# A change to a kernel

A Trainium2 kernel in raw Bass. Each change is traced through the code before it is run; then its result is given, and at the end why.

## The inputs

From the reference program:

~~~python
D_MODEL = 1024
BATCH = 1
SEQ = 256
DEPTH = 1
HEAD_DIM = 128
DSA_HEADS = 4
MOBA_HEADS = 4
IDX_HEADS = 8
IDX_DIM = 64
DSA_TOPK_MAX = 256
MOBA_BLOCK = 256
MOBA_TOPK = 3
D_FF = -(-8 * D_MODEL // 768) * 256
ROPE_THETA = 10000.0
EPS = 1e-6
NEG = -1e30
DSA_Q_BLOCK = 128
MOBA_Q_BLOCK = 32
DSA_W = DSA_HEADS * HEAD_DIM
MOBA_W = MOBA_HEADS * HEAD_DIM
IN_SIZES = (DSA_W, DSA_W, DSA_W, IDX_HEADS * IDX_DIM, IDX_DIM, IDX_HEADS,
            MOBA_W, MOBA_W, MOBA_W, D_MODEL, D_MODEL)
IN_W = sum(IN_SIZES)
N_MOD = 6
DEPTH_2 = 2
N_A_LAYERS = DEPTH_2 // 2
N_B_LAYERS = DEPTH_2 - N_A_LAYERS
D_FF_2 = 2816
CONV_WIDTH = 3
N_HEADS = 16
HEAD_DIM_2 = D_MODEL // N_HEADS
N_KV_GROUPS = 4
HEADS_PER_GROUP = N_HEADS // N_KV_GROUPS
CMP_BLOCK = 32
CMP_STRIDE = 16
CMP_HIDDEN = 4 * HEAD_DIM_2
SEL_BLOCK = 64
N_SELECT = 16
WINDOW = 512
N_BRANCH = 3
N_KV_SLOTS = 6
QUERY_CHUNK = 32
FORCE_SCORE = 1e9
MASK_SCORE = -1e30
_drawn_inputs = setup_inputs
def setup_inputs(seed=0):
    out = dict(first_inputs(seed))
    for name, value in second_inputs(seed + 1).items():
        if name != "x":
            out[name + "_2"] = value
    return out
def setup_inputs(seed=0):
    import zlib
    import numpy as np
    out = dict(_drawn_inputs(seed))
    spreads = {}
    factors = {'g_mix_norm': 3.996,
     'g_ffn_norm': 2.802,
     'g_q_dsa': 8.0,
     'g_k_dsa': 8.0,
     'g_q_moba': 8.0,
     'g_k_moba': 8.0,
     'ffn_norm_2': 4.331,
     'kv_norm_2': 8.0,
     'cmp_pos_2': 3.219,
     'cmp_b1_2': 61.434,
     'k_norm_2': 8.0,
     'q_norm_2': 8.0}
    for name, (base, spread) in spreads.items():
        noise = np.random.default_rng([zlib.crc32(name.encode()), seed]).standard_normal(out[name].shape)
        drawn = base * np.exp(spread * noise) if base else spread * noise
        out[name] = __import__('jax').numpy.asarray(drawn.astype(out[name].dtype))
    for name, factor in factors.items():
        out[name] = (out[name] * factor).astype(out[name].dtype)
    return out
~~~

## The kernel

This version passes the check below. Parts that the changes do not touch are left out, as marked.

~~~python
from contextlib import ExitStack
import numpy as np
import concourse.bass as bass
from concourse import mybir
ALU = mybir.AluOpType
ACT = mybir.ActivationFunctionType
F32 = mybir.dt.float32
F32R = mybir.dt.float32r
BF16 = mybir.dt.bfloat16
AX = mybir.AxisListType
P = 128
T = 256
TT = T // P
D = 1024
KT = D // P
FF = 2816
GC = 256
NJ = FF // GC
UNIT = 2048
RING = 3
EARLY = 6
EARLY_MODS = (2, 0, 3)
SIDE_MODS = (4, 5, 6)
SIDE = 2
LATE_MODS = (9, 10, 11)
LATE_AT = 100
LATE_BUFFER = (0, 1, 0, 1, 2, 3)
FIRST_PAIR = (2, 1, 2, 1, 2)
HD = 128
NH = 4
IH, ID = 8, 64
TOPK = 64
NQ, DH, NG = 16, 64, 4
CB, CS = 32, 16
NC = (T - CB) // CS + 1
EPS = 1e-6
NEG = -1e30
TAKEN = -3e38
HI_SCALE = (IH ** -0.5) * (ID ** -0.5)
C_ID, C_SEL, C_COSH, C_SINH = 0, 128, 256, 512
C_COSI, C_SINI, C_MASK, C_CM, C_CV, C_END = 768, 896, 1024, 1280, 1312, 1344
# ... lines 42 to 61 left out
NSA_STEPS = [(g, qt) for g in range(NG) for qt in range(TT)]
def nsa_units(step):
    return [(br, kt) for br in range(2) for kt in range(NSA_STEPS[step][1] + 1)]
THIRD = {("bb", 1): -1, ("qg", 1): -2}
def pair_no(pi):
    return 2 if pi < 0 else pi % 2
def slot_step(c):
    return [step for step in range(len(NSA_STEPS)) for _ in nsa_units(step)][c]
def make_plan():
    plan, units = [], []
    def add(kind, **a):
        item = dict(a, kind=kind)
        plan.append(item)
        return item
    def lin(stage, chunk, parts, before_evac=()):
        for part in range(parts):
            add("lin", stage=stage, chunk=chunk, part=part, parts=parts, unit=len(units))
            units.append((stage, chunk, part))
        plan.extend(before_evac)
        add("evac", stage=stage, chunk=chunk)
    def tgroup(stage, n, **a):
        return [dict(a, kind="tp", stage=stage, g=g) for g in range(n)]
    def ffn(f, stage, norm, then=None):
        body = add("ffn", f=f, stage=stage, norm=norm, unit=len(units) - 2)
        for j in range(NJ + 1):
            if 0 < j < NJ:
                units.extend([(stage, j, 0), (stage, j, 1)])
            if j > 0:
                units.append((stage + "_d", j - 1, 0))
        for q in range(4):
            if q == 3 and then:
                plan.extend(tgroup("norm", 2, norm=then))
            add("dn", of=body, q=q)
    def norm_rest(n):
        plan.extend(tgroup("norm", 4, norm=n)[2:])
        add("square")
    def begin_glu(stage, norm, pair=0, inside=None, frees=None):
        u = len(units)
        units.extend([(stage, 0, 0), (stage, 0, 1)])
        add("gu", unit=u, sub=0, pair=pair, frees=frees)
        norm_rest(norm) if inside is None else plan.extend(inside)
        add("gu", unit=u, sub=1, pair=pair)
    def lin_out(stage, then, inside=()):
        part(stage, 0, 0, 2, inside=inside)
        part(stage, 0, 1, 2)
        plan.extend(evac(stage, 0))
        add("lin", stage=stage, chunk=1, part=0, parts=2, unit=len(units))
        units.append((stage, 1, 0))
        by_token_tile(stage, 1, 1, 2, between=tgroup("norm", 2, norm=then))
    def nsa_attention():
        pairs = 2 * len(NSA_STEPS)
        def pair(i):
            a = [dict(kind="nexp", pair=i)] if i >= 0 else []
            a += [dict(kind="nscale", pair=i - 1)] if i >= 1 else []
            return a + [dict(kind=kind, pair=i + 1) for kind in ("nq", "nmax") if i + 1 < pairs]
        def pn(step):
            unit = sum(len(nsa_units(i)) for i in range(step))
            return [dict(kind="tp", stage="pn", g=0, c=unit + n_, step=step, br=br, kt=kt, last=(br, kt) == nsa_units(step)[-1])
                    for n_, (br, kt) in enumerate(nsa_units(step))]
        def one(kind, **a):
            return [dict(a, kind=kind)]
        def pc(tt):
            return one("tp", stage="pc", g=0, c=tt, tt=tt)
        part("gn", 0, 0, 1, [evac("gn"), tgroup("qn", 2, c=0), one("then split", unit=len(units) - 1), one("tp", stage="gnt", g=0)])
        part("qg", 1, 0, 2, inside=[one("nsa", c=0) + pair(-1), pair(0)])
        part("qg", 1, 1, 2, [pn(0), evac("qg", 1)], [pair(1), pair(2)], held=True)
        plan.extend(pair(3) + tgroup("qn", 2, c=1) + one("qss"))
        plan.extend(pair(4) + one("csq") + pn(1))
        plan.extend(pair(5) + one("nsa", c=1) + one("cs", tt=0))
        plan.extend(pair(6) + one("cse", tt=0) + one("cs2", tt=0) + one("cs", tt=1) + hold(5, 5) + pn(2))
        plan.extend(pair(7) + pc(0) + one("cse", tt=1) + one("cs2", tt=1) + one("nv", step=0))
        plan.extend(pair(8) + hold(4, 5) + pc(1) + one("nv", step=1) + one("nout", step=0) + pn(3))
        plan.extend(pair(9) + one("nv", step=2) + one("nout", step=1))
        plan.extend(pair(10) + one("nv", step=3) + pn(4) + one("nout", step=2))
        plan.extend(pair(11) + one("nout", step=3) + one("nv", step=4))
        plan.extend(pair(12) + pn(5) + one("nout", step=4))
        plan.extend(pair(13) + one("nv", step=5))
        plan.extend(pair(14) + pn(6) + one("nout", step=5))
        part("wo", 0, 0, 2, [pair(15), one("nv", step=6)], held=True)
        early = one("then split", unit=len(units) + 2 - RING)
        part("wo", 1, 0, 2, inside=[one("nscale", pair=15) + one("nout", step=6) + early, pn(7)], held=True)
        plan.extend(one("nv", step=7) + one("nout", step=7))
        add("then split", unit=len(units) + 2 - RING)
        part("wo", 0, 1, 2, [evac("wo", 0)])
        by_token_tile("wo", 1, 1, 2, between=tgroup("norm", 2, norm=8))
    def norm(n, plain):
        if plain:
            plan.extend(tgroup("norm", 4, norm=n))
            add("square")
        else:
            add("square")
            add("scale_x", norm=n)
            plan.extend(tgroup("normf", 4, norm=n))
    def attention(items):
        steps = []
        for i in range(len(items) + 2):
            s = []
            if i < len(items):
                s += [dict(items[i], kind="qk"), dict(items[i], kind="sm")]
            if 1 <= i <= len(items):
                s.append(dict(items[i - 1], kind="tp", stage="p", g=0))
            if i >= 2:
                s.append(dict(items[i - 2], kind="pv"))
            steps.append(s)
        return steps
    def by_token_tile(stage, chunk, number, parts, between=(), behind=(), last=False):
        u = len(units)
        units.append((stage, chunk, number))
        for tt in range(TT):
            add("lin", stage=stage, chunk=chunk, part=number, parts=parts, unit=u, sub=tt, subs=TT, by_tt=True)
            add("evac", stage=stage, chunk=chunk, tt=tt)
            if tt == 0:
                plan.extend(between)
        plan.extend(behind)
        if not last:
            add("then split", unit=u)
    def part(stage, chunk, number, parts, after=(), inside=(), held=False, pieces=False):
        subs = len(inside) if inside else 1
        for q in range(subs):
            add("lin", stage=stage, chunk=chunk, part=number, parts=parts, unit=len(units), sub=q, subs=subs)
            if inside:
                plan.extend(inside[q])
            if pieces:
                add("then piece", unit=len(units) - 1, q=q)
        units.append((stage, chunk, number))
        for a in after:
            plan.extend(a)
        if not held:
            add("then split", unit=len(units) - 1)
    def kvt(c, n):
        return [dict(kind="tp", stage="kvt", g=g, c=c) for g in range(n)]
    def evac(stage, chunk=0):
        return [dict(kind="evac", stage=stage, chunk=chunk)]
    def hold(times, at):
        return [dict(kind="hold", times=times, at=at)]
    def mod(m, half):
        return [dict(kind="mod", m=m, half=half)]
    def mod_load(m):
        return mod(m, 0) + mod(m, 1)
    def mod_row(m, half):
        return [dict(kind="tp", stage="mrow", g=m, c=half)]
    def mod_rows(m):
        return mod_row(m, 0) + mod_row(m, 1)
    def mod_row2(m):
        return [dict(kind="tp", stage="mrow2", g=m)]
    def mod_sum(m):
        return [dict(kind="tp", stage="mod", g=m)]
    def topk(tt, piece):
        return [dict(kind="topk", tt=tt, piece=piece)]
    def spread(steps, parts):
        n = 4 * parts
        quarters = [sum(steps[k * len(steps) // n:(k + 1) * len(steps) // n], []) for k in range(n)]
        return [quarters[4 * p_:4 * p_ + 4] for p_ in range(parts)]
# ... lines 215 to 221 left out
    plan.extend(mod_rows(2) + xt[:2] + mod_sum(2) + xt[2:] + mod_rows(0) + mod_sum(0) + mod_a[:1])
    add("then split", unit=-RING)
    plan.extend(xh[:2] + mod_load(3) + mod_load(1) + mod_rows(3))
    part("qi", 0, 0, 2, [mod_sum(1), [dict(kind="warm", times=10)], mod_a[1:], [dict(kind="then split", unit=1 - RING)], xh[2:]],
         [mod_sum(3) + mod_row(1, 0), mod_row(1, 1)])
    part("qi", 0, 1, 2, [evac("qi"), mod(4, 0)])
    part("ki", 0, 0, 1, [mod_row(4, 0), evac("ki"), mod(4, 1)])
    part("qb", 0, 0, 2, [mod_row(4, 1), [dict(kind="kir")], mod(5, 0)], [[dict(kind="tp", stage="kiu", g=0)], []])
    part("qb", 0, 1, 2, [mod_sum(4), tgroup("qi", 2), tgroup("ki", 1), mod_row(5, 0), evac("qb"), mod(5, 1)])
    part("kb", 0, 0, 2, [mod_row(5, 1), mod(6, 0)])
    part("kb", 0, 1, 2, [mod_sum(5), tgroup("qb", 2), mod_row(6, 0), evac("kb"), mod(6, 1)], [index[0], [], index[1], index[2]])
    rot = [[dict(kind="rot", tt=tt)] for tt in range(TT)] + [[dict(kind="rot scale")]]
    part("vb", 0, 0, 2, [mod_row(6, 1)], [[], index[3], index[4], index[5] + rot[0]])
    part("vb", 0, 1, 2, [mod_sum(6), evac("vb")], [rot[1], index[6], index[7], rot[2]])
    steps = attention([dict(b="moba", h=h, tt=tt) for h in range(NH) for tt in range(TT)])
    inside = spread(steps, 4)
    part("ga", 0, 0, 2, [topk(0, 0)], [tgroup("kb", 2) + inside[0][0]] + inside[0][1:])
    part("ga", 0, 1, 2, [evac("ga"), topk(0, 1)], inside[1])
    part("ga", 1, 0, 2, [topk(0, 2)], inside[2])
    part("ga", 1, 1, 2, [evac("ga", 1), topk(0, 3), mod(7, 0)], inside[3])
    part("qa", 0, 0, 2, [mod_row(7, 0), mod(7, 1), topk(1, 0)])
    part("qa", 0, 1, 2, [mod_row(7, 1), evac("qa"), mod(8, 0)])
    part("ka", 0, 0, 2, [mod_sum(7), mod_row(8, 0), mod(8, 1), topk(1, 1)])
    part("ka", 0, 1, 2, [tgroup("qa", 2), mod_row(8, 1), evac("ka")])
    part("va", 0, 0, 2, [mod_sum(8), topk(1, 2), topk(1, 3)])
    part("va", 0, 1, 2, [tgroup("ka", 2), evac("va")], held=True)
    steps = attention([dict(b="dsa", h=h, tt=tt) for h in range(NH) for tt in range(TT)])
    inside = spread(steps, 3)
    part("gb", 0, 0, 2, [], inside[0], held=True, pieces=True)
    part("gb", 0, 1, 2, [evac("gb")], inside[1], held=True, pieces=True)
    part("gb", 1, 0, 2, [tgroup("o", 4)[:2]], inside[2], pieces=True)
    part("gb", 1, 1, 2, [evac("gb", 1), tgroup("o", 4)[2:]])
    add("sigmoid")
    part("bb", 0, 0, 1, [mod_load(9)])
    part("ba", 0, 0, 1, [evac("bb", 0)])
    part("bb", 1, 0, 1, [mod_row2(9), evac("ba", 0), mod_sum(9), evac("bb", 1), tgroup("merged", 4)[:2]])
    add("mod_a", norm=1, half=0)
    by_token_tile("ba", 1, 0, 1, behind=mod_load(10))
    part("out1", 0, 0, 2, [mod_load(11)], [tgroup("merged", 4)[2:], []])
    part("out1", 0, 1, 2, [evac("out1", 0)])
    part("out1", 1, 0, 2)
    by_token_tile("out1", 1, 1, 2, last=True)
    add("square")
    add("scale_x", norm=1)
    plan.extend(mod_row2(10) + mod_row2(11) + mod_sum(10) + mod_sum(11))
    plan.extend(tgroup("normf", 4, norm=1)[:2] + hold(3, 4))
    begin_glu("f0", 1, FIRST_PAIR[0], tgroup("normf", 4, norm=1)[2:])
    add("then split", unit=len(units) - 3)
    ffn(0, "f0", 1, then=2)
    begin_glu("f1", 2, FIRST_PAIR[1], frees=3)
    ffn(1, "f1", 2, then=3)
    begin_glu("cv", 3)
    conv = [[dict(kind="conv", g=g)] for g in range(4)]
    glu_t = [dict(kind="gt", j=j) for j in range(4)]
    add("then split", unit=len(units) - 2)
    add("gp", j=0, half=1, unit=len(units) - 1)
    for j in range(1, 4):
# ... lines 279 to 286 left out
    part("cb", 1, 0, 2)
    plan.extend(tgroup("cb", 4)[:2])
    by_token_tile("cb", 1, 1, 2)
    lin_out("co", 4, [tgroup("cb", 4)[2:], []])
    begin_glu("f2", 4, FIRST_PAIR[2])
    ffn(2, "f2", 4, then=5)
    part("kv", 0, 0, 2, inside=[tgroup("norm", 4, norm=5)[2:] + [dict(kind="square")], []])
    part("kv", 0, 1, 2)
    plan.extend(evac("kv", 0))
    part("kv", 1, 0, 2)
    part("kv", 1, 1, 2, [kvt(0, 4), evac("kv", 1)])
    part("kv", 2, 0, 2)
    part("kv", 2, 1, 2, [evac("kv", 2)], [tgroup("norm", 4, norm=6)[:2], []])
    begin_glu("f3", 6, FIRST_PAIR[3], tgroup("norm", 4, norm=6)[2:] + [dict(kind="square")])
    ffn(3, "f3", 6, then=7)
    add("xp", unit=len(units) - 1)
    part("cm", 0, 0, 2, [tgroup("norm", 4, norm=7)[2:]])
    part("cm", 0, 1, 2, [evac("cm", 0)])
    part("cm", 1, 0, 2)
    part("cm", 1, 1, 2, [evac("cm", 1)], [[dict(kind="tp", stage="hc", g=0, c=0)], []])
    part("qg", 0, 0, 2, [[dict(kind="square")]], [[dict(kind="cmp", s=0)], [dict(kind="tp", stage="hc", g=0, c=1)],
                                                  [dict(kind="tp", stage="kc", g=0)], [dict(kind="cmp", s=1)]])
    part("qg", 0, 1, 2, [evac("qg", 0)], held=True)
    nsa_attention()
    begin_glu("f4", 8, FIRST_PAIR[4])
    ffn(4, "f4", 8)
    full, s = [], 0
    def split(upto):
        nonlocal s
        while s <= upto and s < len(units):
            full.append(dict(kind="split", unit=s))
            s += 1
    for item in plan:
        if item["kind"] == "then split":
            split(item["unit"] + RING)
            continue
        if item["kind"] == "then piece":
            u = item["unit"] + RING
            if item["q"] == 0:
# ... lines 326 to 330 left out
        if item["kind"] == "lin" and "sub" not in item:
            split(item["unit"] + RING)
        if item["kind"] == "gp":
            split(item["unit"] + RING)
        if item["kind"] == "ffn":
            n = 3 * NJ
# ... lines 337 to 339 left out
    def number(key, n=1):
        count[key] = count.get(key, 0) + n
        return count[key] - n
    raw, issue = {}, []
    unit_raw, pair_after, pi_of = {}, {}, {}
    def transfer(*entry):
        if entry[0] == "mod" and entry[1] in LATE_MODS:
            r = -LATE_AT - number("late")
        elif entry[0] == "mod" and entry[1] in SIDE_MODS:
            r = -1 - number("side")
        else:
            r = number("early") if entry[0] == "mod" and entry[1] in EARLY_MODS else EARLY + number("ring")
        raw[r] = entry
        issue.append(r)
        return r
    last_p = None
    for item in full:
        k = item["kind"]
        item["n"] = number("kind " + k)
        if k == "split" or (k == "piece" and item["q"] == 0):
            unit_raw[item["unit"]] = transfer("unit", item["unit"])
        if k == "mod":
            item["raw"] = transfer("mod", item["m"], item["half"])
        if k == "lin" and item["part"] == 0 and item.get("sub", 0) == 0:
            if (item["stage"], item["chunk"]) in (("cm", 0), ("qg", 0), ("wo", 0)) and count["pi"] % 2:
                number("pi")
            if item["stage"] == "bb" and item["chunk"]:
# ... lines 367 to 374 left out
        if k == "evac":
# ... lines 376 to 380 left out
            if st in ("qi", "qb", "kb", "qa", "ka"):
                item["rope"] = number("rope")
            if st in ("qb", "kb", "qa", "ka", "qg") or (st == "kv" and item["chunk"]):
                item["nq"] = number("nq")
        if k == "cmp" and item["s"] == 0:
            item["nq"] = number("nq")
        if k == "tp":
            item["tg"] = number("tg")
            if item["stage"] == "mrow":
# ... lines 390 to 396 left out
            if item["stage"] == "p":
                last_p = item["tg"], count.get("it tp", 0)
        if k == "ffn":
            item["tg"], item["hl"], item["gi"] = number("tg", NJ), number("hl", NJ), number("gi", NJ)
# ... lines 401 to 408 left out
        if k == "gt":
            item["tg"], item["gi"] = number("tg"), count["gi"] - 1
        if k in ("gu", "ffn", "nsa"):
            item["pairs_before"] = [count.get(f"pair{q}", 0) for q in range(2)]
        if k in ("qk", "sm", "pv") or (k == "tp" and item["stage"] == "p"):
            item["it"] = number("it " + k)
    find, made = {}, {}
    for item in full:
        k, st = item["kind"], item.get("stage")
        if k == "tp" and st in ("mrow", "mrow2"):
            find["of", item["g"]] = item["of"]
        if k == "tp" and st == "mod":
            find["sum of", find["of", item["g"]]] = item["tg"]
        if k == "tp":
            key = item["it"] if st == "p" else (item["c"], item["g"]) if "c" in item else item["g"]
            find["tg", st, key] = item["tg"]
            if st == "pn" and item["last"]:
                find["tg", "step", item["step"]] = item["tg"]
            if st in ("norm", "normf", "o", "merged", "cb"):
                made = dict(made, **{str(2 * item["g"] + q): ("tp", item["tg"]) for q in range(2)})
        if k == "xh":
            made = dict(made, **{str(2 * item["g"] + q): ("xh", item["g"]) for q in range(2)})
        if k == "evac" and (st == "qg" or (st == "kv" and item["chunk"])):
            find["nq", st, item["chunk"]] = item["nq"]
        if k == "lin":
# ... lines 434 to 447 left out
def turn(r):
    return (r - EARLY) // RING + 1
PAIRED = ("norm", "normf", "o", "merged")
def two_block_program(nc, A, out):
    plan, units, raws, issue, unit_raw, find, pair_after, freed = make_plan()
    def rows(w):
        return w.rearrange("(k p) n -> p k n", p=P)
# ... lines 455 to 460 left out
    def unit_source(u):
        stage, c, part = units[u]
        ks = slice(4 * part, 4 * part + 4)
        if stage in in_at:
# ... lines 465 to 468 left out
        if stage in plain:
# ... lines 470 to 472 left out
        if stage == "cv":
            v = rows(A["conv_w_in_2"][0])[:, ks, D:3 * D].rearrange("p k (s n) -> p k s n", s=2)
            return v[:, :, :, GC * c:GC * c + GC], UNIT
        if stage == "qg":
            return rows(A["nsa_w_qg_2"][0])[:, ks, 512 * c:512 * c + 512], UNIT
        if stage == "gn":
            return rows(A["nsa_w_qg_2"][0])[:, :, D:D + 48], KT * 48
        if stage == "cm":
# ... lines 481 to 485 left out
    with ExitStack() as ctx:
        def sb(name, shape, dt=F32):
            return ctx.enter_context(nc.sbuf_tensor(name, [P, *shape], dt))
        sems = {}
        def sem(name):
            if name not in sems:
                sems[name] = ctx.enter_context(nc.semaphore(name))
            return sems[name]
# ... lines 494 to 530 left out
        def carve(*shape):
            n = int(np.prod(shape))
            v = arena[:, used[0]:used[0] + n]
            used[0] += n
            assert used[0] <= arena_size, (used[0], arena_size)
            if len(shape) == 1:
                return v
            names = "abcd"[:len(shape)]
            return v.rearrange(f"p ({' '.join(names)}) -> p {' '.join(names)}",
                               **{k: s for k, s in zip(names[1:], shape[1:])})
# ... lines 541 to 603 left out
        v_bd = carve(NG, 256)
        gn = carve(TT, 48)
        q_n = carve(8, T)
        pqn = kv_d_flat[:, 0:1024].rearrange("p (t n) -> p t n", t=TT)
        pc_s = carve(16, 16)
        pc = carve(NQ, 32)
        pc_t = arena[:, 0:TT * 512].rearrange("p (t g q) -> p t g q", t=TT, g=NG)
        small = carve(64)
# ... lines 612 to 616 left out
        bank = [ctx.enter_context(nc.psum_tensor(f"bank{b}", [P, 512], F32)) for b in range(8)]
        def mask_of(item):
            if item["b"] == "dsa":
                return mask_d[:, item["tt"], 0:P * (item["tt"] + 1)]
            return const[:, C_MASK + P * (1 - item["tt"]):C_MASK + 2 * P]
        def wait_group(eng, tg):
            eng.wait_ge(sem(f"t_free{tg % 2}"), tg // 2 + 1)
        def wait_operand(eng, made):
            if made[0] == "xh":
                eng.wait_ge(sem("xh_done"), made[1] + 1)
            else:
                wait_group(eng, made[1])
        def wait_bank(eng, tg):
            if tg >= 2:
                eng.wait_ge(sem(f"t_free{tg % 2}"), tg // 2)
        def wait_pair(eng, pi):
            eng.wait_ge(sem(f"pair_free{pair_no(pi)}"), pair_after[pi])
        def wait_product(eng, stage, chunk):
            eng.wait_ge(sem("unit_used"), find["unit", stage, chunk] + 1)
        def act_group(item, jb):
            return item["tg"] + jb + (len(item["keys"]) if jb >= 2 else 0)
        def glu_bank(f, jb, tt):
            return bank[tt if jb else 2 * FIRST_PAIR[f] + tt]
# ... lines 640 to 642 left out
        def unit_view(ring, u, shape):
            v = ring[:, u % RING, 0:int(np.prod(shape))]
            names = "abc"[:len(shape)]
            return v.rearrange(f"p ({' '.join(names)}) -> p {' '.join(names)}",
                               **{k: s for k, s in zip(names[1:], shape[1:])})
        def unit_size(u):
            return unit_source(u)[1]
        class Tick:
            def __init__(self, eng, name):
                self.eng, self.sem, self.count = eng, sem(name), 0
            def __call__(self, ins):
                ins.then_inc(self.sem, 1)
                self.count += 1
                return self.count
            def wait(self, n=None):
                self.eng.wait_ge(self.sem, self.count if n is None else n)
            def step(self, ins):
                self(ins)
                self.wait()
        def ffn_loop():
            return 3, 3
# ... lines 664 to 666 left out
            def fill(slot, words, src):
                v, full = raw[:, slot, 0:words], sem(f"raw_full{slot}")
                if len(src.shape) == 3:
                    sp.dma_start(v.rearrange("p (k n) -> p k n", k=src.shape[1]), src).then_inc(full, 32)
                    return
                v = v.rearrange("p (k s n) -> p k s n", k=src.shape[1], s=2)
                for half_ in range(2):
                    sp.dma_start(v[:, :, half_, :], src[:, :, half_, :]).then_inc(full, 16)
# ... lines 675 to 742 left out
        def _(pool):
            tick = Tick(pool, "pool_tick")
            def inverse_root(dst, src, width, scale, done):
                tick.step(pool.tensor_scalar(src, src, 1.0 / width, EPS, ALU.mult, ALU.add))
                n = dst.free_size() if callable(dst.free_size) else dst.free_size
                hv = half[0:dst.shape[0], 0:n]
                if len(dst.shape) == 3:
                    hv = hv.rearrange("p (a b) -> p a b", a=dst.shape[1])
                ins = pool.tensor_tensor(dst, src, hv, ALU.pow)
                if scale != 1.0:
                    tick.step(ins)
                    ins = pool.tensor_scalar(dst, dst, scale, None, ALU.mult)
                ins.then_inc(sem(done), 1)
            tick.step(pool.memset(half[:, :], -0.5))
            for item in plan:
# ... lines 758 to 768 left out
                if k == "evac" and item["stage"] == "kv" and item["chunk"]:
                    pool.wait_ge(sem("qss_ready"), item["nq"] + 1)
                    at = slice(NG * (item["chunk"] - 1), NG * item["chunk"])
                    inverse_root(qr[:, :, at], qss[:, :, at], DH, 1.0, "qr_ready")
                if k == "evac" and item["stage"] == "qg":
                    pool.wait_ge(sem("qss_ready"), item["nq"] + 1)
                    c = item["chunk"]
# ... lines 776 to 779 left out
                if k == "lin" and item["stage"] == "kv" and item["chunk"] == 0 and item["part"] == 0 and item["sub"] == 0:
# ... lines 781 to 785 left out
                    pool.memset(v_bd, 0.0)
                    pool.memset(pc, 0.0)
                    pool.memset(kc_bd, 0.0)
                    pool.memset(hc_p, 0.0).then_inc(sem("zeros_ready"), 1)
        @block.scalar
        def _(act):
# ... lines 792 to 801 left out
            assert at == P
            def split(u, r, gate):
                act.wait_ge(sem(f"raw_full{r % RING}"), 32 * turn(r))
                if gate is not None:
                    act.wait_ge(sem("unit_used"), gate)
                words = unit_size(u)
                act.activation(w_hi[:, u % RING, 0:words], raw[:, r % RING, 0:words], ACT.Copy)\
                   .then_inc(sem("hi_ready"), 1)
            for item in plan:
                k = item["kind"]
                if k == "init":
                    act.wait_ge(sem("c_t_done"), 1)
                    act.activation(c_act[:, :, :], bank[5][:, 0:KT].unsqueeze(2).to_broadcast([P, KT, 32]), ACT.Silu)\
                       .then_inc(sem("c_ready"), 1)
                if k == "split":
                    u = item["unit"]
                    split(u, unit_raw[u], u - RING + 1 if u >= RING else None)
                if k == "piece":
                    u, q = item["unit"], item["q"]
# ... lines 821 to 839 left out
                if k == "square" and after_norm:
                    u = after_norm.pop()
                    split(u, unit_raw[u], u - RING + 1)
                if k == "xh":
                    g = item["g"]
# ... lines 845 to 853 left out
                if k == "xh" and g == 1:
                    for i, g in enumerate(("g_q_dsa", "g_k_dsa", "g_q_moba", "g_k_moba")):
                        act.dma_start(gains[:, i, :], A[g].to_broadcast([P, HD])).then_inc(sem("gains_full"), 16)
                    act.dma_start(const[:, C_COSH:], A["const"][:, C_COSH:]).then_inc(sem("tables_full"), 16)
                if k == "tp":
                    st, tg, g = item["stage"], item["tg"], item["g"]
                    b = bank[6 + tg % 2]
                    if st in PAIRED or st in ("qi", "qb", "kb", "qa", "ka", "ki", "kiu", "gnt", "kvt", "qn", "hc", "kc", "pc") or \
                            (st == "mrow" and item["c"] == 0) or st == "mrow2" or \
                            (st == "p" and item["it"] % 2 == 0) or (st == "pn" and item["c"] % 2 == 0):
                        act.wait_ge(sem("t_done"), tg + 1)
                    free = sem(f"t_free{tg % 2}")
# ... lines 866 to 891 left out
                    elif st == "kiu":
                        act.activation(kiw[:, :, :], b[:, 0:2 * P].rearrange("p (t n) -> p t n", t=TT)[:, :, 0:72], ACT.Copy)\
                           .then_inc(free, 1)
                    elif st == "gnt":
                        act.wait_ge(sem("rstd_ready"), 8)
                        for tt in range(TT):
                            ins = act.activation(gn[:, tt, :], b[:, P * tt:P * tt + 48], ACT.Sigmoid, scale=rstd[:, tt:tt + 1])
                        ins.then_inc(free, 1)
                    elif st == "qi":
# ... lines 901 to 904 left out
                    elif st == "kvt":
# ... lines 906 to 908 left out
                        act.activation(x2[64:128, s_, g0:g0 + 2, 0:T - 1], bv[64:128, :, 1:T], ACT.Copy)\
                           .then_inc(free, 1)
                    elif st == "qn":
                        m = 4 * item["c"] + 2 * g
                        act.activation(q_n[:, m:m + 2, :].rearrange("p a b -> p (a b)"), b[:, :], ACT.Copy)\
# ... lines 914 to 925 left out
                    elif st == "kc":
# ... lines 927 to 930 left out
                        ins.then_inc(free, 1)
                    elif st == "pc":
                        act.activation(pc_t[:, item["tt"]].rearrange("p a b -> p (a b)"), b[:, :], ACT.Copy).then_inc(free, 1)
                    elif st == "pn" and item["c"] % 2 == 0:
                        if item["c"] >= 8:
                            act.wait_ge(sem("nv_done"), slot_step(item["c"] - 8) + 1)
# ... lines 937 to 940 left out
                if k == "evac":
# ... lines 942 to 991 left out
                    elif st == "cm":
                        act.activation(hc[0:60], b[0][0:60, 0:256], ACT.Gelu_apprx_tanh).then_inc(free, 1)
                    elif st == "gn":
                        act.activation(gn_t[0:48, :], b[0][0:48, 0:T], ACT.Copy).then_inc(free, 1)
                    elif st == "qg":
                        act.wait_ge(sem("rstd_ready"), 8)
                        if c:
                            act.wait_ge(sem("qss_ready"), item["nq"])
                            act.wait_ge(sem("t_done"), find["tg", "qn", (0, 1)] + 1)
                        for tt in range(TT):
                            ins = act.activation(pqn[:, tt, :], b[tt][:, :], ACT.Copy, scale=rstd[:, tt:tt + 1])
# ... lines 1003 to 1005 left out
                if k == "qss":
                    wait_pair(act, find["pi", "qg", 1])
                    for tt in range(TT):
                        act.activation(junk[:, tt * 512:(tt + 1) * 512], pqn[:, tt, :], ACT.Square).then_inc(sem("qsq_done"), 1)
# ... lines 1010 to 1036 left out
                if k == "nexp":
# ... lines 1038 to 1049 left out
                    ins.then_inc(sem("nexp_done"), 1)
                if k == "nout":
                    step = item["step"]
                    g, qt = NSA_STEPS[step]
# ... lines 1054 to 1056 left out
                if k == "xp":
# ... lines 1058 to 1060 left out
                    u = after_norm.pop()
                    split(u, unit_raw[u], u - RING + 1)
                if k == "gp" and item["half"]:
                    j = item["j"]
# ... lines 1065 to 1081 left out
                        def next_split(q):
                            u = item["unit"] + (2 + 3 * (jb - 1) if jb else 0) + q + RING
                            if u >= len(units) or u < item["have"]:
                                return
                            split_at(u)
                        def split_at(u):
                            act.wait_ge(sem(f"raw_full{unit_raw[u] % RING}"), 32 * turn(unit_raw[u]) + two(32))
                            act.wait_ge(sem("unit_used"), u - RING + 1 + two(3))
                            act.activation(w_hi[:, u % RING, :], raw[:, unit_raw[u] % RING, :], ACT.Copy)\
                               .then_inc(sem("hi_ready"), 1)
                        def key_copies(c):
                            for a in item["keys"] if jb == 2 else ():
                                if a["c"] == c:
                                    act.wait_ge(sem("t_done"), a["tg"] + 1)
                                    act.activation(kn_t[:, c - 1, 2 * a["g"]:2 * a["g"] + 2, :].rearrange("p a b -> p (a b)"),
                                                   bank[6 + a["tg"] % 2][:, :], ACT.Copy).then_inc(sem(f"t_free{a['tg'] % 2}"), 1)
# ... lines 1098 to 1129 left out
        def _(dve):
            tick = Tick(dve, "dve_tick")
            updates, after_norm, after_update = [0], [], []
            def lo_split(u, r, two=lambda a: 0):
                dve.wait_ge(sem("hi_ready"), u + 1 + two(3))
                words = unit_size(u)
                dve.tensor_tensor(w_lo[:, u % RING, 0:words], raw[:, r % RING, 0:words],
                                  w_hi[:, u % RING, 0:words].bitcast(F32), ALU.subtract).then_inc(sem("raw_done"), 1)
            def rope(dst, src, cos, sin, heads, w, done=None):
                n = heads * w
                s3 = src.rearrange("p (h w) -> p h w", h=heads)
                a3 = rope_a[:, 0:n].rearrange("p (h w) -> p h w", h=heads)
                b3 = rope_b[:, 0:n].rearrange("p (h w) -> p h w", h=heads)
                def over(t):
                    return t.unsqueeze(1).to_broadcast([P, heads, t.shape[-1]])
                tick(dve.tensor_tensor(a3, s3, over(cos), ALU.mult))
                tick(dve.tensor_tensor(b3[:, :, 0:w // 2], s3[:, :, w // 2:w], over(sin[:, 0:w // 2]), ALU.mult))
                tick.step(dve.tensor_tensor(b3[:, :, w // 2:w], s3[:, :, 0:w // 2], over(sin[:, w // 2:w]), ALU.mult))
                ins = dve.tensor_tensor(dst, rope_a[:, 0:n], rope_b[:, 0:n], ALU.add)
                tick.step(ins) if done is None else ins.then_inc(sem(done), 1)
            def update(tt, nb, src, how):
                xv = x[:, tt, 512 * nb:512 * nb + 512]
                if how == "half":
                    ins = dve.scalar_tensor_tensor(xv, src, 0.5, xv, ALU.mult, ALU.add)
                elif how == "one":
                    ins = dve.tensor_tensor(xv, src, xv, ALU.add)
                else:
# ... lines 1157 to 1164 left out
            def keys(c):
                dve.wait_ge(sem("qr_ready"), find["nq", "kv", c] + 1)
                if c == 2:
                    dve.wait_ge(sem("t_done"), find["tg", "kvt", (0, 3)] + 1)
                for tt in range(TT):
                    kv3 = kps[c - 1][:, tt, :].rearrange("p (g w) -> p g w", g=NG)
                    tick.step(dve.tensor_tensor(kv3, kv3, qr[:, tt, NG * (c - 1):NG * c].unsqueeze(2).to_broadcast([P, NG, DH]), ALU.mult))
                    for dup in range(2):
                        ins = dve.tensor_tensor(kds[c - 1][:, tt, :, dup, :], kv3, kg[:, c, :].unsqueeze(1).to_broadcast([P, NG, DH]), ALU.mult)
                        ins.then_inc(sem("kd_done"), 1) if tt and dup else tick(ins)
            def compressed_operand():
                wait_group(dve, find["tg", "kvt", (0, 2)])
                wait_group(dve, find["tg", "kvt", (0, 3)])
                for s_ in range(2):
                    pos = cols1[:, 96 + 16 * s_:96 + 16 * s_ + 16]
                    for g in range(NG):
                        xv = x2[:, s_, g, :].rearrange("p (n a) -> p n a", a=CS)
                        for e in range(2):
                            dst = xpf[:, s_, 8 * e:8 * e + 8, NC * g:NC * g + NC].rearrange("p k n -> p n k")
                            ins = dve.tensor_tensor(dst, xv[:, e:e + NC, 0:CS:2],
                                                    pos[:, 8 * e:8 * e + 8].unsqueeze(1).to_broadcast([P, NC, 8]), ALU.add)
                            ins.then_inc(sem("xp_full"), 1) if g == NG - 1 and e else tick(ins)
            def compressed_operand_lo(s_):
                dve.wait_ge(sem("xp_hi_ready"), s_ + 1)
                dve.tensor_tensor(blocks[s_][1].rearrange("p a b -> p (a b)"), xpf[:, s_].rearrange("p a b -> p (a b)"),
                                  blocks[s_][0].rearrange("p a b -> p (a b)").bitcast(F32), ALU.subtract)\
                   .then_inc(sem("xp_ready"), 1)
            def wait_rows(item, st, c):
                if item.get("tt") == 0:
                    dve.wait_ge(sem("half_done"), item["half"] + 1)
                else:
                    wait_product(dve, st, c)
            for item in plan:
                k = item["kind"]
                if k == "square" and after_norm:
                    u = after_norm.pop()
                    lo_split(u, unit_raw[u])
                if k == "split":
                    lo_split(item["unit"], unit_raw[item["unit"]])
                if k == "piece":
# ... lines 1205 to 1232 left out
                if k == "scale_x":
                    dve.wait_ge(sem("rstd_ready"), item["norm"] + 1)
                    for tt in range(TT):
                        ins = dve.tensor_scalar(o1[:, tt, :], x[:, tt, :], rstd[:, tt:tt + 1], None, ALU.mult)
                        ins.then_inc(sem("xn_ready"), 1)
                if k == "tp":
                    st, tg, g = item["stage"], item["tg"], item["g"]
                    b = bank[6 + tg % 2]
# ... lines 1241 to 1285 left out
                    if st == "p" and item["it"] % 2:
                        n = P * (item["tt"] + 1)
                        dve.wait_ge(sem("t_done"), tg + 1)
                        dve.tensor_copy(pt_s[:, item["it"] % 2, 0:n], b[:, 0:n]).then_inc(free, 1)
                    if st == "pn" and item["c"] % 2:
                        dve.wait_ge(sem("t_done"), tg + 1)
                        if item["c"] >= 8:
# ... lines 1293 to 1312 left out
                if k == "evac":
# ... lines 1314 to 1328 left out
                    elif st in ("out1", "co", "wo"):
                        for tt in range(TT) if "tt" not in item else [item["tt"]]:
                            wait_rows(item, st, c)
                            update(tt, c, b[tt][:, :], 0 if st == "out1" else "one")
                    elif st in ("qb", "kb", "qa", "ka"):
                        gi = ("qa", "ka", "qb", "kb").index(st)
# ... lines 1335 to 1399 left out
                if k == "qss":
                    dve.wait_ge(sem("qr_ready"), find["nq", "qg", 0] + 1)
                    for tt in range(TT):
                        dve.wait_ge(sem("qsq_done"), tt + 1)
# ... lines 1404 to 1446 left out
                if k == "nsa":
                    h8 = slice(8 * item["c"], 8 * item["c"] + 8)
                    dve.wait_ge(sem("qr_ready"), find["nq", "qg", item["c"]] + 1)
                    dve.tensor_scalar(rqp[:, :, h8], rqn[:, :, h8], -1.0, None, ALU.mult).then_inc(sem("rqp_ready"), 1)
                if k == "nmax":
# ... lines 1452 to 1461 left out
                if k == "nscale":
# ... lines 1463 to 1466 left out
                    if item["pair"] == 0:
                        wait_group(dve, find["tg", "gnt", 0])
                    tick.step(dve.reciprocal(rc[:, c:c + 4], sm[:, c:c + 4]))
                    gate = gn[:, qt, :].rearrange("p (h j) -> p h j", j=3)[:, 4 * g + 2 * half_:4 * g + 2 * half_ + 2, 1:3]
# ... lines 1471 to 1495 left out
                if k == "cs2":
# ... lines 1497 to 1500 left out
                    if tt:
                        dve.wait_ge(sem("t_done"), find["tg", "pc", (0, 0)] + 1)
                    tick.step(dve.tensor_reduce(small[:, 16:32], v, AX.X, ALU.add))
                    tick.step(dve.reciprocal(small[:, 32:48], small[:, 16:32]))
# ... lines 1505 to 1544 left out
                        def next_lo(q):
                            u = item["unit"] + (2 + 3 * (jb - 1) if jb else 0) + q + RING
                            if u >= len(units) or u < item["have"]:
                                return
                            lo_split(u, unit_raw[u], two)
# ... lines 1550 to 1587 left out
        def _(pe):
            def free_pairs(item, pairs=(0, 1)):
                for q in pairs:
                    if item["pairs_before"][q]:
                        pe.wait_ge(sem(f"pair_free{q}"), item["pairs_before"][q])
            def three(dst, hi, lo, whi, wlo, start, stop):
                pe.matmul(dst, hi, whi, start=start, stop=False)
                pe.matmul(dst, hi, wlo, start=False, stop=False)
                return pe.matmul(dst, lo, whi, start=False, stop=stop)
            def glu_unit(u, half_, need=None, two=lambda a: 0, kks=range(4), pair=0):
                pe.wait_ge(sem("raw_done"), u + 1 + two(3))
                for kk in kks:
                    kt = 4 * half_ + kk
                    if need is not None and kt % 2 == 0:
                        wait_operand(pe, need[str(kt)])
                    wv = [r_[:, u % RING, 512 * kk:512 * kk + 512] for r_ in (w_hi, w_lo)]
                    for tt in range(TT):
                        ins = three(bank[2 * pair + tt][:, :], h_hi[:, kt, tt * P:(tt + 1) * P], h_lo[:, kt, tt * P:(tt + 1) * P],
                                    wv[0], wv[1], kt == 0, kt == KT - 1)
                return ins
            def down_product(u, fb, kk, nb, tt, start, stop):
                at = D * kk + 512 * nb
                return three(bank[2 + 2 * tt + nb][:, :], f_hi[:, fb, kk, tt * P:(tt + 1) * P], f_lo[:, fb, kk, tt * P:(tt + 1) * P],
                             w_hi[:, u % RING, at:at + 512], w_lo[:, u % RING, at:at + 512], start, stop)
            def glu_transposes(tg, gi, two=lambda a: 0, one=0):
                if tg >= 2:
                    pe.wait_ge(sem(f"t_free{tg % 2}"), tg // 2 + one)
                for tt in range(TT):
                    pe.wait_ge(sem("act_ready"), 2 * gi + tt + 1 + two(2))
                    for kk in range(2):
                        ins = pe.transpose(bank[6 + tg % 2][:, kk * T + tt * P:kk * T + (tt + 1) * P],
                                           glu_a[:, tt, kk * P:(kk + 1) * P], ident)
                ins.then_inc(sem("t_done"), 1)
            for item in plan:
# ... lines 1622 to 1705 left out
                if k == "tp":
# ... lines 1707 to 1783 left out
                    elif st == "qn":
                        wait_pair(pe, find["pi", "qg", item["c"]])
                        for kk in range(2):
                            for tt in range(TT):
# ... lines 1788 to 1824 left out
                if k == "qk":
# ... lines 1826 to 1835 left out
                    lhs, rhs = q_t[:, h, tt * P:(tt + 1) * P], k_t[:, h, 0:n]
                    pe.matmul(bank[4 + it % 2][:, 0:n], lhs, rhs, start=True, stop=True).then_inc(sem("qk_done"), 1)
                if k == "pv":
                    it, tt, h = item["it"], item["tt"], item["h"]
# ... lines 1840 to 1857 left out
                if k == "csq":
                    wait_group(pe, find["tg", "kc", 0])
                    for g in range(2):
                        wait_group(pe, find["tg", "qn", (1, g)])
                    pe.wait_ge(sem("v_bd_ready"), 1)
                    pe.wait_ge(sem("kc_ready"), 1)
# ... lines 1864 to 1875 left out
                if k == "nq":
# ... lines 1877 to 1879 left out
                    if half_ == 0 and qt == 0:
                        wait_group(pe, find["tg", "qn", (g // 2, g % 2)])
                    if item["pair"] >= 2:
                        pe.wait_ge(sem("nexp_done"), item["pair"] - 1)
# ... lines 1884 to 1887 left out
                    for j in (2 * half_, 2 * half_ + 1):
                        pe.matmul(bank[j][:, 0:2 * n].rearrange("p (b n) -> p b n", b=2)[:, :, n - P:n], eye_h[:, :], mask_h[:, :, :],
                                  start=False, stop=True).then_inc(sem("nq_done"), 1)
                if k == "nv":
                    step = item["step"]
# ... lines 1893 to 1896 left out
                    if step >= 2:
                        pe.wait_ge(sem("nout_done"), step - 1)
                    wait_group(pe, find["tg", "pc", (qt, 0)])
                    last = find["tg", "step", step]
                    units_ = nsa_units(step)
# ... lines 1902 to 1927 left out
                    def key_transposes(c):
                        for a in item["keys"]:
                            if a["c"] == c:
                                wait_bank(pe, a["tg"])
                                pe.wait_ge(sem("kd_done"), c)
                                for kk in range(2):
                                    for tt in range(TT):
                                        at = T * kk + P * tt
                                        ins = pe.transpose(bank[6 + a["tg"] % 2][:, at:at + P],
                                                           kds[c - 1][:, tt, 2 * a["g"] + kk, :, :].rearrange("p a b -> p (a b)"), ident)
                                ins.then_inc(sem("t_done"), 1)
# ... lines 1939 to 1985 left out
_INS = ["x", "c", "w_mod", "b_mod", "g_mix_norm", "g_ffn_norm", "w_in", "g_q_dsa", "g_k_dsa", "g_q_moba", "g_k_moba",
# ... lines 1987 to 1989 left out
def kernel(**inputs):
# ... lines 1991 to 1996 left out
    for name in _INS:
        a = _np.ascontiguousarray(inputs[name])
        arrays[f"in_{name}_dram"] = a
        args[name] = nc.dram_tensor(f"in_{name}_dram", a.shape, _mybir.dt.from_np(a.dtype), kind="ExternalInput").ap()
    arrays["const_dram"] = constant_table()
    args["const"] = nc.dram_tensor("const_dram", (P, C_END), F32, kind="ExternalInput").ap()
    out = nc.dram_tensor("out_0_dram", (T, D), F32, kind="ExternalOutput").ap()
# ... lines 2004 to 2007 left out
~~~

## The check

Each version is built for the chip and then run in the instruction-level simulator with its race detector on. The run must end, and the outputs must be finite and agree with the reference within bounds. A version can fail by a data race, a semaphore race, a deadlock, NaN or inf, wrong values, a read of memory that it has not written, or a refusal by the build. The simulator fills memory that was never written with NaN and refuses most reads of bytes that still belong to an earlier tile.

## Change 1, to the kernel above

~~~diff
--- before.py
+++ after.py
@@ -122,17 +122,18 @@
             return [dict(a, kind=kind)]
         def pc(tt):
             return one("tp", stage="pc", g=0, c=tt, tt=tt)
-        part("gn", 0, 0, 1, [evac("gn"), tgroup("qn", 2, c=0), one("then split", unit=len(units) - 1), one("tp", stage="gnt", g=0)])
-        part("qg", 1, 0, 2, inside=[one("nsa", c=0) + pair(-1), pair(0)])
+        wo_split = [one("then split", unit=len(units) + i) for i in range(2)]
+        part("gn", 0, 0, 1, [evac("gn"), tgroup("qn", 2, c=0), one("then split", unit=len(units) - 2), one("tp", stage="gnt", g=0)], held=True)
+        part("qg", 1, 0, 2, inside=[one("nsa", c=0) + pair(-1), pair(0)], held=True)
         part("qg", 1, 1, 2, [pn(0), evac("qg", 1)], [pair(1), pair(2)], held=True)
         plan.extend(pair(3) + tgroup("qn", 2, c=1) + one("qss"))
         plan.extend(pair(4) + one("csq") + pn(1))
         plan.extend(pair(5) + one("nsa", c=1) + one("cs", tt=0))
         plan.extend(pair(6) + one("cse", tt=0) + one("cs2", tt=0) + one("cs", tt=1) + hold(5, 5) + pn(2))
         plan.extend(pair(7) + pc(0) + one("cse", tt=1) + one("cs2", tt=1) + one("nv", step=0))
-        plan.extend(pair(8) + hold(4, 5) + pc(1) + one("nv", step=1) + one("nout", step=0) + pn(3))
+        plan.extend(pair(8) + wo_split[0] + hold(4, 5) + pc(1) + one("nv", step=1) + one("nout", step=0) + pn(3))
         plan.extend(pair(9) + one("nv", step=2) + one("nout", step=1))
-        plan.extend(pair(10) + one("nv", step=3) + pn(4) + one("nout", step=2))
+        plan.extend(pair(10) + wo_split[1] + one("nv", step=3) + pn(4) + one("nout", step=2))
         plan.extend(pair(11) + one("nout", step=3) + one("nv", step=4))
         plan.extend(pair(12) + pn(5) + one("nout", step=4))
         plan.extend(pair(13) + one("nv", step=5))
~~~

### Trace

1. The hunk, line by line.
- `wo_split` is new: two "then split" items whose units are taken from `len(units)` on entry to `nsa_attention`.
- The `gn` part: its inner "then split" goes from `len(units) - 1` to `len(units) - 2`, and `held=True` drops its closing split.
- `qg` 1,0 gets `held=True`, which drops its closing split.
- `wo_split[0]` comes after `pair(8)`, and `wo_split[1]` after `pair(10)`.
- Touched: the w_hi/w_lo ring (slot u % 3), the raw slots, and semaphores `hi_ready`, `raw_done`, `unit_used`. No tensor, bank or shape is new.

2. Unit numbers. Let U be `len(units)` on entry. `part("qg", 0, 0, ...)` made U-2 and `part("qg", 0, 1, ..., held=True)` made U-1. Then gn = U, qg 1,0 = U+1, qg 1,1 = U+2, wo 0,0 = U+3, wo 1,0 = U+4, wo 0,1 = U+5, wo 1,1 = U+6. Arguments of `part` are evaluated before its `units.append`, so in the gn call `len(units)` is U.

3. Splits before the change. A "then split" runs `split(item["unit"] + RING)` with RING = 3.
- The close of qg 0,0 has unit U-2, so splits reach U+1.
- Inside gn, unit U-1 reaches U+2.
- The close of gn, unit U, reaches U+3.
- The close of qg 1,0, unit U+1, reaches U+4.
So U+2 is split before qg 1,1 begins.

4. Splits after the change.
- The close of qg 0,0 still reaches U+1.
- Inside gn, unit U-2 reaches U+1, and `while s <= upto` adds nothing.
- gn and qg 1,0 are held and add none.
- qg 1,1 was already held.
- `wo_split[0]` has unit U and reaches U+3, adding U+2 and U+3.
- `wo_split[1]` has unit U+1 and reaches U+4.
The first split of U+2 now stands after `pair(8)`, while the product that consumes U+2 stands before `pair(1)`.

5. Does anything else split U+2 earlier? `if item["kind"] == "lin" and "sub" not in item: split(...)` does not apply, since `part` always adds `sub=q`. "then piece" needs `pieces=True`, which these parts lack. The `ffn` branch is partly left out, but f3 has six later units before gn (four cm, two qg). The in-loop split `u = item["unit"] + (2 + 3 * (jb - 1) if jb else 0) + q + RING` looks ahead only RING. Also a split of U+2 carries the gate `u - RING + 1` = U on `unit_used`, so it needs qg 0,1 finished. The original inner split placed it just after that. The `after_norm` deferral fires on `square` or `xp`, neither of which occurs in this stretch. No earlier source remains.

6. Queue by queue from qg 1,1.
- PE: the body of `lin` is left out; the same ring's consumer `glu_unit` shows the protocol, `pe.wait_ge(sem("raw_done"), u + 1 ...)`. For U+2 the value is U+3. `raw_done` stands at U+2, as units 0 to U+1 have been subtracted.
- DVE: `lo_split` of U+2 is its only incrementer to U+3, and it waits `hi_ready` U+3. It stands in plan order behind the `nmax` items of pairs 2 and up, whose scores come from the PE's `nq` items after the qg 1,1 product.
- ACT: `split(U+2)` stands behind `evac("qg", 1)`, which reads `b[tt]` of that product, and behind `qss`, which has `wait_pair(act, find["pi", "qg", 1])`.
PE needs DVE and ACT; both need PE.

7. Could the vector and scalar queues run past these items? The Trainium skill describes ScalarE/VectorE queues as strict FIFO, and each block issues in `for item in plan` order. The later split cannot jump ahead. Nor can `nq` of `pair(1)` overtake: PE matmuls start in program order, and its wait sits in front of them.

8. Could the ring slot of U+2 already hold valid data? (U+2) % 3 is the slot of U-1, qg 0,1's weights. Only a `lin` with no `raw_done` wait would use them, and even then `csq` and the second `qn` group would process wrong values. The working kernel needs that wait, so the stall is what is met.

9. The remaining places. DMA transfers are numbered by `transfer` at each split, so the order of units is unchanged; the raw buffers are filled for U+2 but not consumed. `wo_split[0]` at U+3 has gate U+1 (gn used) and `wo_split[1]` at U+4 has gate U+2 (qg 1,0 used); both gates are sound by themselves. The later `early` split has unit U+4+2-3 = U+3 and reaches U+6, as before. No race from delaying these splits is seen in the printed lines.

10. Weighing: the split of U+2 moved behind its own consumer, on every schedule. The circle PE → `raw_done` → DVE/ACT → the product of qg 1,1 cannot be broken, and it is reached before any output is written. The forecast is a deadlock; the only unseen part is the text of the `lin` wait.

Verdict before the run: it deadlocks (chance of passing: 4 in 100).

### Result

The version deadlocked.

~~~text
DeadlockException: Deadlock detected!
simulate(): machine quiescent with 22 timeline(s) still parked — deadlock:
  core 0 I-2247: parked on SemWait { wait: SyncWait { sync_type: semaphore, id: 164, ant_name: Some("nmax_ready"), wait_mode: sem_ge_imm, wait_value: Some(3), wait_reg: None }, receive_overhead_ns: 4 }
  core 0 I-4073: parked on SemWait { wait: SyncWait { sync_type: semaphore, id: 187, ant_name: Some("nq_done"), wait_mode: sem_ge_imm, wait_value: Some(5), wait_reg: None }, receive_overhead_ns: 7 }
[cut]
~~~

## Trying a fix

Steps 4 and 6 found it. `nq_done` 5 and `nmax_ready` 3 belong to pair 2, behind the qg 1,1 product; the PE's line is cut. U+2 must be split before that product: the inner "then split" needs `len(units) - 1`; every hold can stay.

~~~diff
--- before.py
+++ after.py
@@ -124,5 +124,5 @@
             return one("tp", stage="pc", g=0, c=tt, tt=tt)
         wo_split = [one("then split", unit=len(units) + i) for i in range(2)]
-        part("gn", 0, 0, 1, [evac("gn"), tgroup("qn", 2, c=0), one("then split", unit=len(units) - 2), one("tp", stage="gnt", g=0)], held=True)
+        part("gn", 0, 0, 1, [evac("gn"), tgroup("qn", 2, c=0), one("then split", unit=len(units) - 1), one("tp", stage="gnt", g=0)], held=True)
         part("qg", 1, 0, 2, inside=[one("nsa", c=0) + pair(-1), pair(0)], held=True)
         part("qg", 1, 1, 2, [pn(0), evac("qg", 1)], [pair(1), pair(2)], held=True)
~~~

The inner split again reaches U+2, gated only on qg 0,1, so the qg 1,1 product gets its weights. The delayed splits then add U+3 and U+4 alone, each before its wo product, with gates on finished products. Transfer order and counts stay the same. The remaining risk is a left-out access that relied on the earlier split waits for its ordering, which seems unlikely. Chance of passing: 90 in 100.

The patched version passed the check.

The pass confirms that the inner split of U+2 cures the deadlock; the patched version was not run on a chip. Both holds and the delayed splits of U+3 and U+4 stay, so only the shortened reach is given up. "gated only on qg 0,1" is false: ACT's `split` also waits for `raw_full`, and `lo_split` for `hi_ready`. The printed `nq` increments `nq_done` twice per pair, which makes 5 the first count of pair 2. Placing `nmax_ready` 3 at pair 2 rests on left-out lines, as does the item in which each of the two waits stands.

## Why change 1 failed

The rule comes from the code: no unit's split may stand, in the queue of ACT or DVE, behind a wait that only the product of that unit or later PE work can meet. Placing the split in plan order before the first `lin` item that consumes the unit is the simple way to keep it. Before the change, U+2 was protected by the split inside gn; had that one fallen short, the close of gn would still have reached past U+2. A chip would hang too: the Trainium skill's page on debugging hangs names unsatisfiable semaphore waits as a cause (not run).

The trace in hindsight. The forecast was right. Steps 4 to 6 decided it. One detail is inexact: steps 4 and 6 treat the product as one item that stands before `pair(1)` and pair 2's `nq`, but with `inside` of two lists only sub 0 does, and sub 1 follows `pair(1)`. Sub 0 already needs the split, so the conclusion holds. Step 6 names `evac("qg", 1)` and `qss` as what ACT waits behind. They do stand ahead of the split, but the message suggests that ACT parks earlier, likely at pair 2's `nexp`. Steps 6 and 8 rested on the left-out wait of `lin`, and step 5 partly on the left-out `ffn` branch. Step 10 is therefore wrong to call the `lin` wait the only unseen part. The deadlock, and the pass of the patched version with the split of U+2 put back, settle both doubts in substance.

To carry over. When a change delays or drops look-ahead splits of a weight ring, recompute the highest unit that each remaining split reaches, and look for a unit whose split now comes after its product in plan order. Such a split deadlocks if a wait ahead of it on its in-order engine needs that product or PE work queued behind it.
